# A change to a kernel

A Trainium2 kernel in Tile for eight cores. Each change is traced through the code before it is run; then its result is given, and at the end why.

## The inputs

From the reference program:

~~~python
D_MODEL = 1024
BATCH = 1
SEQ = 1024
DEPTH = 1
FOX_HEADS = 8
FOX_HEAD_DIM = 64
FOX_WIDTH = FOX_HEADS * FOX_HEAD_DIM
Q_BLOCK = 128
GLA_HEADS = 4
GLA_KEY_DIM = 64
GLA_VAL_DIM = 128
GLA_K_WIDTH = GLA_HEADS * GLA_KEY_DIM
GLA_V_WIDTH = GLA_HEADS * GLA_VAL_DIM
GLA_GATE_RANK = 16
GLA_TAU = 16.0
GLA_CHUNK = 64
POOL_WINDOWS = (2, 4, 8, 16)
POOL_GROUPS = len(POOL_WINDOWS)
POOL_GROUP_DIM = 128
POOL_WIDTH = POOL_GROUPS * POOL_GROUP_DIM
N_BRANCHES = 3
RMS_EPS = 1e-6
IN_SPLITS = (FOX_WIDTH, FOX_WIDTH, FOX_WIDTH, FOX_HEADS,
             GLA_K_WIDTH, GLA_K_WIDTH, GLA_V_WIDTH, GLA_GATE_RANK,
             POOL_WIDTH,
             FOX_WIDTH, GLA_V_WIDTH, POOL_WIDTH,
             N_BRANCHES * D_MODEL)
IN_WIDTH = sum(IN_SPLITS)
kernel_name = 'hybrid_fox_gla_pool_gated_block'
_drawn_inputs = setup_float32
def setup_float32(seed: int = 0) -> dict:
    key = jax.random.key(0)
    ks = jax.random.split(key, 18)
    f32 = jnp.float32
    def nrm(k, shape, std):
        return jax.random.normal(k, shape, f32) * std
    return {
        'x': nrm(ks[0], (BATCH, SEQ, D_MODEL), 1.0),
        'c': nrm(ks[1], (BATCH, D_MODEL), 1.0),
        'w_ada': nrm(ks[2], (DEPTH, D_MODEL, 3 * D_MODEL), 0.5 * D_MODEL ** -0.5),
        'b_ada': nrm(ks[3], (DEPTH, 3 * D_MODEL), 0.01),
        'g_pre': 1.0 + nrm(ks[4], (DEPTH, D_MODEL), 0.1),
        'g_post': 1.0 + nrm(ks[5], (DEPTH, D_MODEL), 0.1),
        'w_in': nrm(ks[6], (DEPTH, D_MODEL, IN_WIDTH), D_MODEL ** -0.5),
        'b_forget': 2.0 + nrm(ks[7], (DEPTH, FOX_HEADS), 0.5),
        'w_gla_gate': nrm(ks[8], (DEPTH, GLA_GATE_RANK, GLA_K_WIDTH), GLA_GATE_RANK ** -0.5),
        'b_gla_gate': nrm(ks[9], (DEPTH, GLA_K_WIDTH), 0.1),
        'g_gla_norm': 1.0 + nrm(ks[10], (DEPTH, GLA_V_WIDTH), 0.1),
        'w_pool': nrm(ks[11], (DEPTH, POOL_GROUPS, POOL_GROUP_DIM, POOL_GROUP_DIM), POOL_GROUP_DIM ** -0.5),
        'pool_scale': 1.0 + nrm(ks[12], (DEPTH, POOL_WIDTH), 0.1),
        'w_br_fox': nrm(ks[13], (DEPTH, FOX_WIDTH, D_MODEL), FOX_WIDTH ** -0.5),
        'w_br_gla': nrm(ks[14], (DEPTH, GLA_V_WIDTH, D_MODEL), GLA_V_WIDTH ** -0.5),
        'w_br_pool': nrm(ks[15], (DEPTH, POOL_WIDTH, D_MODEL), POOL_WIDTH ** -0.5),
        'w_out': nrm(ks[16], (DEPTH, D_MODEL, D_MODEL), D_MODEL ** -0.5),
    }
def setup_float32(seed=0):
    import zlib
    import numpy as np
    out = dict(_drawn_inputs(seed))
    spreads = {}
    factors = {'b_ada': 4.411, 'b_gla_gate': 5.77, 'g_gla_norm': 2.82, 'pool_scale': 3.156}
    for name, (base, spread) in spreads.items():
        noise = np.random.default_rng([zlib.crc32(name.encode()), seed]).standard_normal(out[name].shape)
        drawn = base * np.exp(spread * noise) if base else spread * noise
        out[name] = jnp.asarray(drawn.astype(out[name].dtype))
    for name, factor in factors.items():
        out[name] = (out[name] * factor).astype(out[name].dtype)
    return out
def setup_inputs():
    return {k: jnp.asarray(v).astype(jnp.bfloat16) for k, v in setup_float32(0).items()}
~~~

## The kernel

This version passes the check below.

~~~python
import numpy as np
import ml_dtypes
from contextlib import ExitStack
import concourse.bass as bass
from concourse import mybir
from concourse.libnrt import get_dma_mask_from_physical
from concourse.replica_groups import PhysicalAddress, logical_to_physical_core_id
BF = mybir.dt.bfloat16
F32 = mybir.dt.float32
ACTF = mybir.ActivationFunctionType
ALU = mybir.AluOpType
AX = mybir.AxisListType
GROUPS = [list(range(8))]
HEAD = ("core_a", "core_b")
ALLAX = ("core_a", "core_b", "hbm")
O_FQ, O_FK, O_FV, O_FF = 0, 512, 1024, 1536
O_GQ, O_GK, O_GV, O_LR = 1544, 1800, 2056, 2568
O_PU = 2584
O_ZF, O_ZG, O_ZP = 3096, 3608, 4120
O_M = 4632
def input_shard_spec():
    return {
        "x": (None, ALLAX, None),
        "w_ada": (None, None, ALLAX),
        "b_ada": (None, ALLAX),
        "b_forget": (None, ALLAX),
        "w_gla_gate": (None, None, HEAD),
        "b_gla_gate": (None, HEAD),
        "g_gla_norm": (None, HEAD),
        "w_pool": (None, HEAD, None, "hbm"),
        "pool_scale": (None, ALLAX),
    }
def _consts():
    idx = np.arange(128)
    ident = np.eye(128, dtype=np.float32)
    mask_s = np.where(idx[None, :] > idx[:, None], -1e30, 0.0)
    mask_t = mask_s.T
    tri = (idx[:, None] <= idx[None, :]).astype(np.float32)
    ones = np.ones((128, 128), np.float32)
    sel = np.zeros((128, 3, 128), np.float32)
    for k, r in enumerate((5, 6, 7)):
        sel[r, k, :] = 1.0
    cb = np.concatenate([ident, mask_s, mask_t, tri, ones, sel.reshape(128, 384)], axis=1)
    cf = np.concatenate([tri, ones, ident[:, :8]], axis=1)
    bands = np.zeros((4, 128, 2, 144), np.float32)
    for g, w in enumerate((2, 4, 8, 16)):
        tp = idx[:, None]
        t = np.arange(144)[None, :]
        win = ((t - w < tp) & (tp <= t)).astype(np.float32)
        eye = (tp == t).astype(np.float32)
        bands[g, :, 0] = win / np.minimum(t + 1, w) - eye
        bands[g, :, 1] = win / w - eye
    b16 = ml_dtypes.bfloat16
    return cb.astype(b16), cf.astype(np.float32), bands.reshape(4 * 128, 288).astype(b16)
def kernel(tc, ins, outs):
    nc = tc.nc
    out = outs[0]
    x, w_in = ins["x"], ins["w_in"]
    cb_np, cf_np, band_np = _consts()
    cb_d = nc.inline_tensor(cb_np, name="cb_const")
    cf_d = nc.inline_tensor(cf_np, name="cf_const")
    band_d = nc.inline_tensor(band_np, name="band_const")
    half_d = nc.inline_tensor(np.repeat(np.arange(2, dtype=np.float32), 64).reshape(128, 1), name="half_const")
    ET = mybir.EngineType
    V, A, G = nc.vector, nc.scalar, nc.gpsimd
    with (
        tc.sbuf_pool(name="const", bufs=1) as cp,
        tc.psum_pool(name="psm", bufs=8) as psm,
        ExitStack() as st,
    ):
        st.enter_context(tc.manual_schedule(engines={ET.Activation, ET.DVE, ET.PE, ET.SP, ET.Pool}))
        def small():
            return psm.tile([128, 512], F32, name="small")
        rows = cp.tile([8, 128], BF, name="rows")
        rows2 = cp.tile([11, 128], BF, name="rows2")
        cols = cp.tile([128, 8], BF, name="cols")
        cols2 = cp.tile([128, 11], BF, name="cols2")
        c_col, gpre, bada = cols[:], cols2[:, 0:8], cols2[:, 8:11]
        cb = cp.tile([128, 8 * 128], BF, name="cb")
        ident = cp.tile([128, 128], BF, name="ident")
        cf = cp.tile([128, 264], F32, name="cf")
        band = cp.tile([128, 2, 144], BF, name="band")
        bfor = cp.tile([128, 1], BF, name="bfor")
        bgla = cp.tile([128, 1], BF, name="bgla")
        ggla = cp.tile([128, 1], BF, name="ggla")
        pscale = cp.tile([64, 1], BF, name="pscale")
        wgate = cp.tile([16, 128], BF, name="wgate")
        wpool = cp.tile([128, 64], BF, name="wpool")
        halfc = cp.tile([64, 1], F32, name="halfc")
        ident = ident[:]
        mask_s = cb[:, 128:256]
        mask_t = cb[:, 256:384]
        tri = cb[:, 384:512]
        ones = cb[:, 512:640]
        wh = cp.tile([128, 8, 512], BF, name="wh")
        wn = cp.tile([128, 8, 273], BF, name="wn")
        wpu = cp.tile([128, 8, 128], BF, name="wpu")
        wpuT = cp.tile([128, 8, 128], BF, name="wpuT")
        hT = cp.tile([128, 8, 1024], BF, name="hT")
        hT_own = cp.tile([128, 8, 128], BF, name="hT_own")
        hT_half = cp.tile([128, 8, 512], BF, name="hT_half")
        nat = cp.tile([128, 8, 192], BF, name="nat")
        gvn = cp.tile([128, 4, 128], BF, name="gvn")
        lrn = cp.tile([128, 4, 16], BF, name="lrn")
        lrT = cp.tile([16, 512], BF, name="lrT")
        wbr = cp.tile([128, 3, 4, 1024], BF, name="wbr")
        oga = [cp.tile([128, 4, 128], BF, name=f"oga{b}") for b in range(3)]
        gall = cp.tile([128, 8, 128], BF, name="gall")
        og_src = cp.tile([128, 8, 128], BF, name="og_src")
        sall = cp.tile([64, 8, 128], F32, name="sall")
        macc = cp.tile([128, 8, 128], BF, name="macc")
        x_own = cp.tile([128, 1024], BF, name="x_own")
        wmp = st.enter_context(tc.sbuf_pool(name="wmp", bufs=3, reuse_waits="tile"))
        wp = st.enter_context(tc.sbuf_pool(name="work", bufs=1, reuse_waits="tile"))
        def f4(name):
            return wp.tile([128, 1024], F32, name=name, tag="f4", bufs=4)
        def tmp(name):
            return wp.tile([128, 1024], BF, name=name, tag="tmp", bufs=3)
        def big16(name):
            return wmp.tile([128, 8, 1024], BF, name=name, tag="big16")
        hr = big16("hr")[:].rearrange("p (a b) c -> p a (b c)", a=4).rearrange("p a (r f) -> p a r f", r=8)
        wada = wp.tile([128, 8, 384], BF, name="wada", tag="ada")
        gpost = wp.tile([128, 1024], BF, name="gpost")
        def wcols(dst, off, n):
            nc.sync.dma_start(
                out=dst,
                in_=w_in[0, :, bass.ds(off, n)].rearrange("(k p) c -> p k c", p=128),
                allow_slow_non_contiguous=True,
            )
        nc.sync.dma_start(out=x_own[:], in_=x[0])
        A.dma_start(out=ident, in_=cb_d[:, 0:128])
        G.dma_start(out=rows[0:8, :], in_=ins["c"][0, :].rearrange("(k p) -> k p", p=128))
        nc.sync.dma_start(out=wada[:], in_=ins["w_ada"][0].rearrange("(k p) c -> p k c", p=128))
        G.dma_start(out=rows2[0:8, :], in_=ins["g_pre"][0, :].rearrange("(k p) -> k p", p=128))
        G.dma_start(out=rows2[8:11, :], in_=ins["b_ada"][0, :].rearrange("(s p) -> s p", p=128))
        A.preload_act_table_set("natural_log_exp_and_others")
        eps = cp.tile([128, 1], F32, name="eps")
        wz = cp.tile([128, 512], BF, name="wz")
        modc = cp.tile([128, 8, 3], F32, name="modc")
        G.memset(eps[:], 1e-6)
        V.memset(wz[:], 0.0)
        cc1 = ExitStack()
        cc = cc1.enter_context(tc.collective(replica_groups=GROUPS, shared_outs=[modc[:]] + [hr[:, q] for q in range(4)], sems=5))
        pid = nc.partition_id()
        head = pid // 2
        half = pid % 2
        wcols(wh[:, :, 0:64], O_ZF + pid * 64, 64)
        wcols(wh[:, :, 64:128], O_ZP + pid * 64, 64)
        nc.sync.dma_start(out=wpool[:], in_=ins["w_pool"][0, 0])
        wcols(wpu[:], O_PU + head * 128, 128)
        e_c = cp.tile([128, 8], F32, name="e_c")
        r_c = cp.tile([128, 8], F32, name="r_c")
        sc = cp.tile([128, 8], BF, name="sc")
        mcol = cp.tile([128, 3], F32, name="mcol")
        acol = cp.tile([128, 8], F32, name="acol")
        ssq = cp.tile([128, 2], F32, name="ssq")
        ssq1 = cp.tile([128, 1], F32, name="ssq1")
        rstd = cp.tile([128, 1], F32, name="rstd")
        lnt = cp.tile([128, 1], F32, name="lnt")
        eps4 = cp.tile([128, 1], F32, name="eps4")
        modf = modc[:].rearrange("p r s -> p (r s)")
        def warm(n):
            for k in range(n):
                nc.tensor.matmul(small()[:], wz[:, 0:128], wz[:], start=True, stop=True)
        qa = wp.tile([128, 1024], BF, name="qa")
        ka = wp.tile([128, 1024], BF, name="ka")
        ff = cp.tile([128, 8], F32, name="ff")
        sgn = cp.tile([128, 1], F32, name="sgn")
        zer = cp.tile([128, 8], F32, name="zer")
        lfx = cp.tile([128, 8], F32, name="lfx")
        gsc = cp.tile([128, 1], F32, name="gsc")
        bglaf = cp.tile([128, 1], F32, name="bglaf")
        nbgla = cp.tile([128, 1], F32, name="nbgla")
        bforf = cp.tile([128, 1], F32, name="bforf")
        pscf = cp.tile([64, 1], F32, name="pscf")
        G.memset(sgn[0:64, :], -1.0 / 16)
        G.memset(sgn[64:128, :], 1.0 / 16)
        G.memset(zer[:], 0.0)
        G.memset(lfx[:], 0.0)
        G.memset(eps4[:], 4e-6)
        warm(7)
        junk = f4("junk")
        xn = cp.tile([128, 1024], BF, name="xn")
        xT = [cp.tile([128, 512], BF, name=f"xT{q}") for q in range(2)]
        A.activation(junk[:, 0:512], x_own[:, 0:512], ACTF.Square, accum_out=ssq[:, 0:1])
        V.scalar_tensor_tensor(junk[:, 512:1024], x_own[:, 512:1024], 1.0, x_own[:, 512:1024], ALU.mult, ALU.mult, accum_out=ssq[:, 1:2])
        V.tensor_tensor(ssq1[:], ssq[:, 0:1], ssq[:, 1:2], ALU.add)
        A.activation(lnt[:], ssq1[:], ACTF.Ln, scale=1.0 / 1024, bias=eps[:])
        A.activation(rstd[:], lnt[:], ACTF.Exp, scale=-0.5)
        p_c = psm.tile([128, 8], BF, name="small")
        nc.tensor.transpose(p_c[:], rows[:], ident[0:8, 0:8])
        V.tensor_copy(cols[:], p_c[:])
        A.activation(e_c[:], c_col, ACTF.Exp, scale=-1.0)
        V.tensor_scalar(xn[:], x_own[:], rstd[:], None, ALU.mult)
        p_t = [psm.tile([128, 4, 128], F32, name="small") for q in range(2)]
        for k in range(8):
            nc.tensor.matmul(p_t[k // 4][:, k % 4, :], xn[:, k * 128:(k + 1) * 128], ident, start=True, stop=True)
        V.tensor_copy(xT[0][:], p_t[0][:].rearrange("p k t -> p (k t)"))
        A.copy(xT[1][:], p_t[1][:].rearrange("p k t -> p (k t)"))
        V.tensor_scalar(e_c[:], e_c[:], 1.0, None, ALU.add)
        V.reciprocal(r_c[:], e_c[:])
        V.tensor_tensor(sc[:], r_c[:], c_col, ALU.mult)
        p_c2 = psm.tile([128, 11], BF, name="small")
        nc.tensor.transpose(p_c2[:], rows2[:], ident[0:11, 0:11])
        V.tensor_copy(cols2[:], p_c2[:])
        warm(1)
        psm_mod = small()
        for s in range(3):
            for k in range(8):
                nc.tensor.matmul(psm_mod[:, s:s + 1], wada[:, k, s * 128:(s + 1) * 128], sc[:, k:k + 1], start=(k == 0), stop=(k == 7))
        warm(3)
        V.tensor_tensor(mcol[:], psm_mod[:, 0:3], bada, ALU.add)
        inc = {}
        for q in (0, None, 1, 2, 3):
            if q is None:
                inc[4] = cc.remote_dma_broadcast_einops(modc[:], mcol[:], remote_sem=cc.sems[4], repeat="R p f -> S p R f")
            else:
                inc[q] = cc.remote_dma_broadcast_einops(hr[:, q], xT[q // 2][:, (q % 2) * 256:(q % 2 + 1) * 256], remote_sem=cc.sems[q], repeat="R p f -> S p R f")
        cc.wait_inc(cc.sems[4], inc[4], acquire=[modc[:]])
        for q in range(4):
            cc.wait_inc(cc.sems[q], inc[q], acquire=[hr[:, q]])
        cc1.close()
        cc2 = ExitStack()
        cc = cc2.enter_context(tc.collective(replica_groups=GROUPS, shared_outs=[sall[:], oga[0][:], oga[1][:], gall[:]], sems=4))
        p_w = [psm.tile([128, 4, 128], F32, name="small") for q in range(2)]
        for k in range(8):
            nc.tensor.matmul(p_w[k // 4][:, k % 4, :], wpu[:, k, :], ident, start=True, stop=True)
        V.tensor_copy(wpuT[:, 0:4, :], p_w[0][:])
        A.copy(wpuT[:, 4:8, :], p_w[1][:])
        warm(2)
        p_wp = small()
        for k in range(8):
            nc.tensor.matmul(p_wp[:, k * 64:(k + 1) * 64], wpuT[:, k, :], wpool[:], start=True, stop=True)
        A.copy(wn[:, :, 0:64], p_wp[:].rearrange("p (k c) -> p k c", k=8))
        wcols(wn[:, :, 64:128], O_FV + pid * 64, 64)
        wcols(wn[:, :, 128:129], O_FF + pid, 1)
        wcols(wh[:, :, 128:192], O_FQ + pid * 64, 64)
        wcols(wh[:, :, 192:256], O_FK + pid * 64, 64)
        nc.sync.dma_start(out=bfor[:], in_=ins["b_forget"][:, :].to_broadcast([128, 1]))
        wcols(wn[:, :, 257:273], O_LR, 16)
        wcols(wn[:, :, 129:257], O_GV + head * 128, 128)
        nc.sync.dma_start(out=wgate[:, 0:64], in_=ins["w_gla_gate"][0])
        nc.sync.dma_start(out=wgate[:, 64:128], in_=ins["w_gla_gate"][0])
        nc.sync.dma_start(out=bgla[0:64, :], in_=ins["b_gla_gate"][0, :].unsqueeze(1))
        nc.sync.dma_start(out=bgla[64:128, :], in_=ins["b_gla_gate"][0, :].unsqueeze(1))
        nc.sync.dma_start(out=cf[:], in_=cf_d[:])
        nc.sync.dma_start(out=cb[:], in_=cb_d[:])
        wcols(wh[:, :, 256:320], O_GQ + head * 64, 64)
        wcols(wh[:, :, 320:384], O_GK + head * 64, 64)
        wcols(wh[:, :, 384:512], O_ZG + head * 128, 128)
        landed = []
        scr = cp.tile([1, 32], BF, name="scr")
        def big_load(dst, src, probe):
            n = len(landed)
            if n >= 3:
                nc.sync.dma_start(out=scr[0:1, n:n + 1], in_=landed[n - 3])
            nc.sync.dma_start(out=dst, in_=src)
            landed.append(probe)
        wms = {}
        def load_wm(b):
            wms[b] = big16("wm")
            c0 = O_M + (2, 0, 1)[b] * 1024
            for k in range(0, 8, 2):
                big_load(wms[b][:, k:k + 2, :], w_in[0, k * 128:(k + 2) * 128, c0:c0 + 1024].rearrange("(k p) c -> p k c", p=128), wms[b][0:1, k, 0:1])
        load_wm(0)
        nc.sync.dma_start(out=band[:], in_=band_d[bass.ds(head * 128, 128), :].rearrange("p (a b) -> p a b", a=2))
        nc.sync.dma_start(out=pscale[:], in_=ins["pool_scale"][0, :].unsqueeze(1))
        nc.sync.dma_start(out=ggla[:], in_=ins["g_gla_norm"][0, :].unsqueeze(1))
        nc.sync.dma_start(out=halfc[:], in_=half_d[bass.ds(half * 64, 64), :])
        load_wm(1)
        load_wm(2)
        for b in range(3):
            w = ins[("w_br_pool", "w_br_fox", "w_br_gla")[b]][0].rearrange("(j p) d -> p j d" if b == 2 else "(p j) d -> p j d", j=4)
            for j in range(0, 4, 2):
                big_load(wbr[:, b, j:j + 2], w[:, j:j + 2], wbr[0:1, b, j, 0:1])
        big_load(gpost[:], ins["g_post"][:, :].to_broadcast([128, 1024]), gpost[0:1, 0:1])
        warm(3)
        V.scalar_tensor_tensor(acol[:], modf[:, 8:16], 1.0, gpre, ALU.add, ALU.mult)
        for k in range(8):
            src = hr[:, k // 2, :, (k % 2) * 128:(k % 2 + 1) * 128]
            dst = hT[:, k, :].rearrange("p (r t) -> p r t", r=8)
            if k in (3, 7):
                A.activation(dst, src, ACTF.Identity, scale=acol[:, k:k + 1], bias=modf[:, k:k + 1])
            else:
                V.tensor_scalar(dst, src, acol[:, k:k + 1], modf[:, k:k + 1], ALU.mult, ALU.add)
        for k in range(8):
            G.tensor_copy(hT_half[:, k, :], hT[:, k, bass.ds(half * 512, 512)])
        V.tensor_copy(hT_own[:], hT[:, :, bass.ds(pid * 128, 128)])
        gcol = cp.tile([128, 8], BF, name="gcol")
        G.tensor_copy(gcol[:], modf[:, 16:24])
        G.tensor_copy(bforf[:], bfor[:])
        G.memset(qa[64:96, :], 0.0)
        G.memset(qa[64:66, :], 1.0)
        G.memset(ka[64:96, :], 0.0)
        G.memset(ka[96:97, :], 1.0)
        G.memset(nat[:, :, 128:192], 1.0)
        G.memset(og_src[:], 0.0)
        G.tensor_copy(bglaf[:], bgla[:])
        G.tensor_scalar(nbgla[:], bgla[:], -1.0, None, ALU.mult)
        G.tensor_copy(pscf[:], pscale[:])
        G.tensor_copy(gsc[:], ggla[:])
        def proj(c0, c1, h, src=None):
            ps = small()
            for k in range(8):
                mv = hT[:, k, h * 512:(h + 1) * 512] if src is None else src[:, k, :]
                nc.tensor.matmul(ps[0:c1 - c0, :], wh[:, k, c0:c1], mv, start=(k == 0), stop=(k == 7))
            return ps
        p_z = [small(), small()]
        for kq in range(4):
            for h in range(2):
                for k in range(2 * kq, 2 * kq + 2):
                    nc.tensor.matmul(p_z[h][:], wh[:, k, 0:128], hT[:, k, h * 512:(h + 1) * 512], start=(k == 0), stop=(k == 7))
        szp = wp.tile([64, 1024], BF, name="szp")[:]
        szf = wp.tile([64, 1024], BF, name="szf")[:]
        A.preload_act_table_set("silu_and_others")
        for h in range(2):
            A.activation(szp[:, h * 512:(h + 1) * 512], p_z[h][64:128, :], ACTF.Silu)
            A.activation(szf[:, h * 512:(h + 1) * 512], p_z[h][0:64, :], ACTF.Silu)
        A.preload_act_table_set("natural_log_exp_and_others")
        def nat_pair(t):
            ps = small()
            for i in range(2):
                for k in range(8):
                    nc.tensor.matmul(ps[:, i * 129:(i + 1) * 129], hT[:, k, (t + i) * 128:(t + i + 1) * 128], wn[:, k, 0:129], start=(k == 0), stop=(k == 7))
            psv = ps[:, 0:258].rearrange("p (i c) -> p i c", i=2)
            V.tensor_copy(ff[:, t:t + 2], psv[:, :, 128])
            A.copy(nat[:, t:t + 2, 0:128], psv[:, :, 0:128])
        def gv_pair(t):
            ps = small()
            for i in range(2):
                for k in range(8):
                    nc.tensor.matmul(ps[:, i * 144:(i + 1) * 144], hT_half[:, k, (t + i) * 128:(t + i + 1) * 128], wn[:, k, 129:273], start=(k == 0), stop=(k == 7))
            psv = ps[:, 0:288].rearrange("p (i c) -> p i c", i=2)
            V.tensor_copy(lrn[:, t:t + 2, :], psv[:, :, 128:144])
            A.copy(gvn[:, t:t + 2, :], psv[:, :, 0:128])
        fill_ps = {}
        tg = wp.tile([128, 3, 8, 128], BF, name="tg", tag="ada")
        def fill_mm(b, q):
            ps = fill_ps[b, q] = small()
            for e in range(4):
                col = (q * 4 + e) * 128
                for k in range(8):
                    nc.tensor.matmul(ps[:, e * 128:(e + 1) * 128], wms[b][:, k, col:col + 128], hT_own[:, k, :], start=(k == 0), stop=(k == 7))
        def fill_out(b, q, eng=None):
            dst, src = tg[:, b, q * 4:(q + 1) * 4, :], fill_ps[b, q][:].rearrange("p (a b) -> p a b", a=4)
            if eng is A:
                A.copy(dst, src)
            else:
                V.tensor_copy(dst, src)
        def fqk(h):
            hs = slice(h * 512, (h + 1) * 512)
            p_fqk = proj(128, 256, h)
            A.mul(qa[0:64, hs], p_fqk[0:64, :], 0.125)
            A.copy(ka[0:64, hs], p_fqk[64:128, :])
        for t in range(0, 8, 2):
            nat_pair(t)
        fa = cp.tile([128, 8], F32, name="fa")
        fm = cp.tile([128, 8], F32, name="fm")
        lf = cp.tile([128, 8], F32, name="lf")
        A.activation(fa[:], ff[:], ACTF.Abs, bias=bforf[:])
        A.activation(fa[:], fa[:], ACTF.Exp, scale=-1.0)
        A.activation(fa[:], fa[:], ACTF.Ln, bias=1.0)
        V.tensor_scalar(fm[:], ff[:], bforf[:], 0.0, ALU.add, ALU.min)
        V.tensor_tensor(lf[:], fm[:], fa[:], ALU.subtract)
        V.tensor_tensor_scan(lfx[:, 1:8], lf[:, 0:7], zer[:, 0:7], 0.0, ALU.add, ALU.add)
        gv_pair(0)
        gv_pair(2)
        p_f = small()
        nc.tensor.matmul(p_f[:, 0:8], cf[:, 0:128], lf[:], start=True, stop=False)
        nc.tensor.matmul(p_f[:, 0:8], cf[:, 128:256], lfx[:], start=False, stop=True)
        hl = cp.tile([128, 8, 2], BF, name="hl")
        V.tensor_scalar(hl[:, :, 0], p_f[:, 0:8], -1.0, None, ALU.mult)
        V.scalar_tensor_tensor(hl[:, :, 1], p_f[:, 0:8], -1.0, hl[:, :, 0], ALU.mult, ALU.subtract)
        p_lr = psm.tile([16, 4, 128], BF, name="small")
        for c in range(4):
            nc.tensor.transpose(p_lr[:, c, :], lrn[:, c, :], ident)
        V.tensor_copy(lrT[:], p_lr[:].rearrange("p c t -> p (c t)"))
        nm = cp.tile([128, 8], BF, name="nm")
        nm2 = cp.tile([128, 4, 2], F32, name="nm2")
        def s_pass(i):
            w = (i + 1) * 128
            for hh, h in enumerate(range(0, w, 512)):
                ps = small()
                e = min(w, h + 512)
                diag = e == w
                nc.tensor.matmul(ps[:, 0:e - h], qa[0:66, i * 128:(i + 1) * 128], ka[0:66, h:e], start=True, stop=not diag, skip_group_check=True)
                if diag:
                    nc.tensor.matmul(ps[:, w - 128 - h:w - h], ident, mask_s, start=False, stop=True, skip_group_check=True)
                dst = nm[:, i:i + 1] if i < 4 else nm2[:, i - 4, hh:hh + 1]
                V.tensor_reduce(dst, ps[:, 0:e - h], AX.X, ALU.max, negate=True)
        def nm_row(h):
            p_nm = small()
            for i in range(4):
                nc.tensor.matmul(p_nm[0:1, i * 128:(i + 1) * 128], nm[:, 4 * h + i:4 * h + i + 1], ident, start=True, stop=True)
            A.copy(qa[96:97, h * 512:(h + 1) * 512], p_nm[0:1, :])
        pT = [wp.tile([128, 1024 - j * 128], BF, name=f"pT{j}") for j in range(8)]
        def st_pass(j, h):
            lo = j * 128
            a, e = max(lo, h * 512), (h + 1) * 512
            ps = small()
            diag = a == lo
            nc.tensor.matmul(ps[:, 0:e - a], ka[0:97, lo:lo + 128], qa[0:97, a:e], start=True, stop=not diag, skip_group_check=True)
            if diag:
                nc.tensor.matmul(ps[:, 0:128], ident, mask_t, start=False, stop=True, skip_group_check=True)
            A.activation(pT[j][:, a - lo:e - lo], ps[:, 0:e - a], ACTF.Exp)
        for h in range(2):
            p_hl = small()
            for i in range(4):
                nc.tensor.matmul(p_hl[0:2, i * 128:(i + 1) * 128], hl[:, 4 * h + i, :], ident, start=True, stop=True)
            A.copy(ka[64:66, h * 512:(h + 1) * 512], p_hl[0:2, :])
        p_gl = small()
        nc.tensor.matmul(p_gl[:], wgate[:], lrT[:], start=True, stop=True)
        ga = f4("ga")[:, 0:512]
        gm = f4("gm")[:, 0:512]
        A.activation(ga, p_gl[:], ACTF.Abs, bias=bglaf[:])
        A.activation(gm, p_gl[:], ACTF.Relu, scale=-1.0, bias=nbgla[:])
        A.activation(ga, ga, ACTF.Exp, scale=-1.0)
        A.activation(ga, ga, ACTF.Ln, bias=1.0)
        fqk(0)
        p_qk = proj(256, 384, 0, hT_half)
        cum = f4("cum")[:, 0:512].rearrange("p (a b) -> p a b", a=4)
        V.tensor_tensor_scan(cum.rearrange("p a b -> p (a b)"), gm, ga, 0.0, ALU.add, ALU.add)
        rel = f4("rel")[:, 0:512].rearrange("p (a b) -> p a b", a=4)
        relf = rel.rearrange("p a b -> p (a b)")
        V.tensor_tensor(rel, cum, cum[:, :, 63:64].to_broadcast([128, 4, 128]), ALU.subtract)
        V.tensor_scalar(relf, relf, -1280.0, 1280.0, ALU.max, ALU.min)
        dif = cp.tile([64, 4, 4], F32, name="dif")
        dec = cp.tile([64, 4, 4], F32, name="dec")
        last = cum[0:64, :, 127]
        mid = cum[0:64, :, 63]
        G.tensor_copy(dif[:, 0, 0:1], cum[0:64, 0, 127:128])
        G.tensor_tensor(dif[:, 0, 1:4], cum[0:64, 1:4, 127], cum[0:64, 0:3, 127], ALU.subtract)
        G.tensor_tensor(dif[:, 1, :], last, mid, ALU.subtract)
        G.tensor_copy(dif[:, 2, 0:1], cum[0:64, 0, 63:64])
        G.tensor_tensor(dif[:, 2, 1:4], cum[0:64, 1:4, 63], cum[0:64, 0:3, 127], ALU.subtract)
        G.tensor_copy(dif[:, 3, :], mid)
        for i in range(4):
            s_pass(i)
        A.activation(relf, relf, ACTF.Exp, scale=sgn[:])
        A.activation(dec[:], dif[:], ACTF.Exp, scale=-1.0 / 16)
        qq = wp.tile([64, 512], BF, name="qq")
        kk = wp.tile([64, 512], BF, name="kk")
        V.tensor_tensor(kk[:], p_qk[64:128, :], relf[64:128, :], ALU.mult)
        V.scalar_tensor_tensor(qq[:], p_qk[0:64, :], 0.125, relf[0:64, :], ALU.mult, ALU.mult)
        fqk(1)
        nm_row(0)
        p_kt = psm.tile([128, 4, 64], BF, name="small")
        for c in range(4):
            nc.tensor.transpose(p_kt[:, c, :], kk[:, c * 128:(c + 1) * 128], cb[0:64, 0:64])
        kkn = wp.tile([128, 4, 64], BF, name="kkn")
        V.tensor_copy(kkn[:], p_kt[:])
        s_pass(4)
        s_pass(5)
        p_zg = proj(384, 512, 0, hT_half)
        zgr = wp.tile([128, 512], BF, name="zgr")
        A.copy(zgr[:], p_zg[:])
        p_u = small()
        for c in range(4):
            nc.tensor.matmul(p_u[0:64, c * 128:(c + 1) * 128], kkn[:, c, :], gvn[:, c, :], start=True, stop=True)
        ub = f4("ub")[0:64, 0:512].rearrange("p (a b) -> p a b", a=4)
        V.tensor_tensor(ub, p_u[0:64, :].rearrange("p (a b) -> p a b", a=4), dec[:, 1, :].unsqueeze(2).to_broadcast([64, 4, 128]), ALU.mult)
        for c in range(1, 4):
            V.scalar_tensor_tensor(ub[:, c, :], ub[:, c - 1, :], dec[:, 0, c:c + 1], ub[:, c, :], ALU.mult, ALU.add)
        inc_s = cc.remote_dma_broadcast_einops(sall[:], ub[:, 3, :], remote_sem=cc.sems[3], repeat="R p f -> S p R f")
        for j in range(4):
            st_pass(j, 0)
        s_pass(6)
        s_pass(7)
        V.tensor_tensor(nm[:, 4:8], nm2[:, :, 0], nm2[:, :, 1], ALU.min)
        op_s = tmp("op_s")[0:64, :]
        for h in range(2):
            p_d = small()
            for i in range(4 * h, 4 * h + 4):
                o = (i % 4) * 128
                nc.tensor.matmul(p_d[0:64, o:o + 128], nat[:, i, 0:64], band[:, min(i, 1), 0:128], start=(o == 0), stop=True, skip_group_check=True)
                if i:
                    nc.tensor.matmul(p_d[0:64, o:o + 16], nat[:, i - 1, 0:64], band[:, min(i - 1, 1), 128:144], start=False, stop=True, skip_group_check=True)
            A.activation(op_s[:, h * 512:(h + 1) * 512], p_d[0:64, :], ACTF.Identity, scale=pscf[:])
        p_sc = small()
        for c in range(4):
            nc.tensor.matmul(p_sc[:, c * 128:(c + 1) * 128], kk[:, c * 128:(c + 1) * 128], qq[:, c * 128:(c + 1) * 128], start=True, stop=True)
        scm = tmp("scm")[:, 0:512].rearrange("p (a b) -> p a b", a=4)
        V.tensor_tensor(scm, p_sc[:].rearrange("p (a b) -> p a b", a=4), tri.unsqueeze(1).to_broadcast([128, 4, 128]), ALU.mult)
        sb = wp.tile([64, 3, 128], BF, name="sb")
        V.tensor_tensor(sb[:], ub[:, 0:3, :], dec[:, 2, 1:4].unsqueeze(2).to_broadcast([64, 3, 128]), ALU.mult)
        V.tensor_tensor(szp, op_s, szp, ALU.mult)
        pat = dict(rearrange="R (p j) (S t) -> S (R p) j t", sizes={"j": 4, "t": 128})
        inc_p = cc.remote_dma_broadcast_einops(oga[0][:], szp, remote_sem=cc.sems[0], **pat)
        cc.wait_inc(cc.sems[3], inc_s, acquire=[sall[:]])
        fill_mm(0, 0)
        nm_row(1)
        fill_out(0, 0)
        for j in range(8):
            st_pass(j, 1)
        sin = cp.tile([64, 1, 128], F32, name="sin")
        sin3 = wp.tile([64, 4, 128], BF, name="sin3")
        V.tensor_scalar(sin[:], sall[:, bass.ds(head * 2, 1), :], halfc[:], None, ALU.mult)
        V.tensor_tensor(sin3[:], sin[:].to_broadcast([64, 4, 128]), dec[:, 3, :].unsqueeze(2).to_broadcast([64, 4, 128]), ALU.mult)
        rl = f4("rl")
        rl0 = f4("rl0")[0:64, :]
        ft1 = tmp("ft1")[0:64, :]
        def pv(h):
            js = range(4 * h + 4)
            hs = slice(h * 512, (h + 1) * 512)
            p_pv = small()
            for j in js:
                a, e = max(j * 128, h * 512), (h + 1) * 512
                nc.tensor.matmul(p_pv[:, a - h * 512:], nat[:, j, 64:192], pT[j][:, a - j * 128:e - j * 128], start=(j == 0), stop=(j == js[-1]), skip_group_check=True)
            A.activation(rl[64:128, hs], p_pv[64:128, :], ACTF.Ln)
            A.activation(rl0[:, hs], rl[64:128, hs], ACTF.Exp, scale=-1.0)
            V.tensor_tensor(ft1[:, hs], p_pv[0:64, :], rl0[:, hs], ALU.mult)
        pv(0)
        fill_mm(0, 1)
        wout = big16("wout")
        for h in range(2):
            for k in range(0, 8, 4):
                big_load(wout[:, k:k + 4, h * 512:(h + 1) * 512], ins["w_out"][0, k * 128:(k + 4) * 128, h * 512:(h + 1) * 512].rearrange("(k p) d -> p k d", p=128), wout[0:1, k, h * 512:h * 512 + 1])
        fill_out(0, 1)
        pv(1)
        V.tensor_tensor(szf, ft1, szf, ALU.mult)
        inc_f = cc.remote_dma_broadcast_einops(oga[1][:], szf, remote_sem=cc.sems[1], **pat)
        p_og = small()
        for c in range(4):
            nc.tensor.matmul(p_og[:, c * 128:(c + 1) * 128], gvn[:, c, :], scm[:, c, :], start=(c == 0), stop=False, skip_group_check=True)
        for c in range(1, 4):
            nc.tensor.matmul(p_og[:, c * 128:(c + 1) * 128], sb[:, c - 1, :], qq[:, c * 128:(c + 1) * 128], start=False, stop=False, skip_group_check=True)
        for c in range(4):
            nc.tensor.matmul(p_og[:, c * 128:(c + 1) * 128], sin3[:, c, :], qq[:, c * 128:(c + 1) * 128], start=False, stop=True, skip_group_check=True)
        osq = tmp("osq")[:, 0:512]
        grs = f4("grs")[:, 0:512]
        gt1 = tmp("gt1")[:, 0:512]
        A.activation(osq, p_og[:], ACTF.Square)
        fill_mm(1, 0)
        fill_out(1, 0)
        p_ss = small()
        nc.tensor.matmul(p_ss[:], ones, osq, start=True, stop=True)
        A.activation(grs, p_ss[:], ACTF.Ln, scale=1.0 / 128, bias=eps[:])
        A.activation(grs, grs, ACTF.Exp, scale=-0.5)
        V.scalar_tensor_tensor(gt1, p_og[:], gsc[:], grs, ALU.mult, ALU.mult)
        fill_mm(1, 1)
        fill_out(1, 1)
        A.preload_act_table_set("silu_and_others")
        A.activation(zgr[:], zgr[:], ACTF.Silu)
        V.tensor_tensor(og_src[:, bass.ds(half * 4, 4), :], gt1.rearrange("p (c t) -> p c t", c=4), zgr[:].rearrange("p (c t) -> p c t", c=4), ALU.mult)
        inc_g = cc.remote_dma_broadcast_einops(gall[:], og_src[:].rearrange("p s t -> p (s t)"), remote_sem=cc.sems[2], rearrange="R p (S t) -> S p R t", sizes={"t": 128})
        cc.wait_inc(cc.sems[0], inc_p, acquire=[oga[0][:]])
        cc.wait_inc(cc.sems[1], inc_f, acquire=[oga[1][:]])
        cc.wait_inc(cc.sems[2], inc_g, acquire=[gall[:]])
        cc2.close()
        G.tensor_copy(oga[2][:].unsqueeze(1), gall[:].rearrange("p (h u) t -> p u h t", u=2)[:, bass.ds(pid // 4, 1), :, :])
        A.activation(tg[:, 0], tg[:, 0], ACTF.Tanh, scale=0.5)
        A.activation(tg[:, 1], tg[:, 1], ACTF.Tanh, scale=0.5)
        fill_mm(2, 0)
        fill_out(2, 0)
        fill_mm(2, 1)
        fill_out(2, 1)
        A.activation(tg[:, 2], tg[:, 2], ACTF.Tanh, scale=0.5)
        A.preload_act_table_set("natural_log_exp_and_others")
        gg = f4("gg")
        for h in range(2):
            hs = slice(h * 512, (h + 1) * 512)
            pg = small()
            for k in range(4):
                nc.tensor.matmul(pg[:, k * 128:(k + 1) * 128], gcol[:, 4 * h + k:4 * h + k + 1].to_broadcast([128, 128]), ident, start=True, stop=True)
            V.tensor_tensor(gg[:, hs], pg[:], gpost[:, hs], ALU.mult)
        ytmp = tmp("ytmp")[:].rearrange("p (a b) -> p a b", a=8)
        for b in range(3):
            for q in range(2):
                ps = small()
                for e in range(4):
                    dt = q * 4 + e
                    for j in range(4):
                        nc.tensor.matmul(ps[:, e * 128:(e + 1) * 128], wbr[:, b, j, dt * 128:(dt + 1) * 128], oga[b][:, j, :], start=(j == 0), stop=(j == 3))
                sl = slice(q * 4, q * 4 + 4)
                dst = macc if b == 0 else ytmp
                V.scalar_tensor_tensor(dst[:, sl, :], tg[:, b, sl, :], 1.0, ps[:].rearrange("p (a b) -> p a b", a=4), ALU.add, ALU.mult)
                if b:
                    V.tensor_tensor(macc[:, sl, :], ytmp[:, sl, :], macc[:, sl, :], ALU.add)
        mT = macc
        oss = cp.tile([128, 3], F32, name="oss")
        os1 = cp.tile([128, 1], F32, name="os1")
        ors = cp.tile([128, 1], F32, name="ors")
        junk2 = wp.tile([128, 512], BF, name="junk2")
        ft = f4("ft")
        p_out = [small() for q in range(3)]
        cuts = [(0, 512), (512, 896), (896, 1024)]
        for q, (a, e) in enumerate(cuts):
            for k in range(8):
                nc.tensor.matmul(p_out[q][:, 0:e - a], mT[:, k, :], wout[:, k, a:e], start=(k == 0), stop=(k == 7))
        for q, (a, e) in enumerate(cuts):
            A.activation(junk2[:, 0:e - a], p_out[q][:, 0:e - a], ACTF.Square, scale=1.0 / 32, accum_out=oss[:, q:q + 1])
            if q < 1:
                V.tensor_tensor(ft[:, a:e], p_out[q][:, 0:e - a], gg[:, a:e], ALU.mult)
        V.tensor_scalar(os1[:], oss[:, 0:1], oss[:, 1:2], oss[:, 2:3], ALU.add, ALU.add)
        A.activation(ors[:], os1[:], ACTF.Ln, bias=eps4[:])
        A.activation(ors[:], ors[:], ACTF.Exp, scale=-0.5)
        V.tensor_tensor(ft[:, 512:896], p_out[1][:, 0:384], gg[:, 512:896], ALU.mult)
        V.tensor_tensor(ft[:, 896:1024], p_out[2][:, 0:128], gg[:, 896:1024], ALU.mult)
        fin = wp.tile([128, 1024], BF, name="fin")
        for q in range(4):
            qs = slice(q * 256, (q + 1) * 256)
            V.scalar_tensor_tensor(fin[:, qs], ft[:, qs], ors[:], x_own[:, qs], ALU.mult, ALU.add)
        every = big16("every")
        with tc.collective(replica_groups=GROUPS, shared_outs=[every[:]], sems=4) as cc:
            recv = cc.sems
            for arm in tc.SwitchCoreId([ET.Pool, ET.SP], n=128):
                rank = arm.logical % 8
                base = arm.logical - rank
                home = [PhysicalAddress.from_phys(logical_to_physical_core_id(base + r, arm.node_id_4), node_id=arm.node_id_4) for r in range(8)]
                masks = [get_dma_mask_from_physical(home[r].phys, home[0].phys) for r in range(8)]
                total = sum(bin(m).count("1") for m in masks[1:])
                for q in range(4):
                    if rank == 0:
                        cc.wait_entry_barrier(synchronizes=[every[:]])
                        break
                    cc.remote_dma(every[:, rank, q * 256:(q + 1) * 256], fin[:, q * 256:(q + 1) * 256], remote_sem=recv[q], pid=home[0].pnc, routing_id=home[0].rid, dma_engine_mask=masks[rank])
                if rank == 0:
                    nc.sync.dma_start(out=out[0, 0:128, 0:512], in_=fin[:, 0:512])
                    nc.sync.dma_start(out=out[0, 0:128, 512:1024], in_=fin[:, 512:1024])
                    for q in range(4):
                        qs = slice(q * 256, (q + 1) * 256)
                        cc.wait_inc(recv[q], total, acquire=[every[:, 1:8, qs]])
                        nc.sync.dma_start(out=out[0, 128:1024, qs].rearrange("(r p) d -> p r d", p=128), in_=every[:, 1:8, qs])
~~~

## The check

Each version is built for the chip and then run in the instruction-level simulator with its race detector on. The run must end, and the outputs must be finite and agree with the reference within bounds. A version can fail by a data race, a semaphore race, a deadlock, NaN or inf, wrong values, a read of memory that it has not written, or a refusal by the build. The simulator fills memory that was never written with NaN and refuses most reads of bytes that still belong to an earlier tile. Tile gives a tile its slot at its first write; tiles of one tag take their slots in the order in which the code first writes them, while other ready work may be reordered; a deadlock over slots is found when the kernel is built.

## Change 1, to the kernel above

~~~diff
--- before.py
+++ after.py
@@ -269,17 +269,17 @@
         nc.sync.dma_start(out=halfc[:], in_=half_d[bass.ds(half * 64, 64), :])
         load_wm(1)
         load_wm(2)
+        big_load(gpost[:], ins["g_post"][:, :].to_broadcast([128, 1024]), gpost[0:1, 0:1])
         for b in range(3):
             w = ins[("w_br_pool", "w_br_fox", "w_br_gla")[b]][0].rearrange("(j p) d -> p j d" if b == 2 else "(p j) d -> p j d", j=4)
             for j in range(0, 4, 2):
                 big_load(wbr[:, b, j:j + 2], w[:, j:j + 2], wbr[0:1, b, j, 0:1])
-        big_load(gpost[:], ins["g_post"][:, :].to_broadcast([128, 1024]), gpost[0:1, 0:1])
-        warm(3)
+        warm(1)
         V.scalar_tensor_tensor(acol[:], modf[:, 8:16], 1.0, gpre, ALU.add, ALU.mult)
         for k in range(8):
             src = hr[:, k // 2, :, (k % 2) * 128:(k % 2 + 1) * 128]
             dst = hT[:, k, :].rearrange("p (r t) -> p r t", r=8)
-            if k in (3, 7):
+            if k in (3,):
                 A.activation(dst, src, ACTF.Identity, scale=acol[:, k:k + 1], bias=modf[:, k:k + 1])
             else:
                 V.tensor_scalar(dst, src, acol[:, k:k + 1], modf[:, k:k + 1], ALU.mult, ALU.add)
@@ -335,9 +335,11 @@
             A.copy(gvn[:, t:t + 2, :], psv[:, :, 0:128])
         fill_ps = {}
         tg = wp.tile([128, 3, 8, 128], BF, name="tg", tag="ada")
-        def fill_mm(b, q):
-            ps = fill_ps[b, q] = small()
-            for e in range(4):
+        def fill_mm(b, q, es=range(4)):
+            if 0 in es:
+                fill_ps[b, q] = small()
+            ps = fill_ps[b, q]
+            for e in es:
                 col = (q * 4 + e) * 128
                 for k in range(8):
                     nc.tensor.matmul(ps[:, e * 128:(e + 1) * 128], wms[b][:, k, col:col + 128], hT_own[:, k, :], start=(k == 0), stop=(k == 7))
@@ -394,15 +396,15 @@
                 nc.tensor.matmul(p_nm[0:1, i * 128:(i + 1) * 128], nm[:, 4 * h + i:4 * h + i + 1], ident, start=True, stop=True)
             A.copy(qa[96:97, h * 512:(h + 1) * 512], p_nm[0:1, :])
         pT = [wp.tile([128, 1024 - j * 128], BF, name=f"pT{j}") for j in range(8)]
+        fill0 = G.to_reg(0.0)
         def st_pass(j, h):
             lo = j * 128
             a, e = max(lo, h * 512), (h + 1) * 512
             ps = small()
-            diag = a == lo
-            nc.tensor.matmul(ps[:, 0:e - a], ka[0:97, lo:lo + 128], qa[0:97, a:e], start=True, stop=not diag, skip_group_check=True)
-            if diag:
-                nc.tensor.matmul(ps[:, 0:128], ident, mask_t, start=False, stop=True, skip_group_check=True)
+            nc.tensor.matmul(ps[:, 0:e - a], ka[0:97, lo:lo + 128], qa[0:97, a:e], start=True, stop=True)
             A.activation(pT[j][:, a - lo:e - lo], ps[:, 0:e - a], ACTF.Exp)
+            if a == lo:
+                G.affine_select(pT[j][:, 0:128], pT[j][:, 0:128], pattern=[[1, 128]], compare_op=ALU.is_ge, fill=fill0, base=0, channel_multiplier=-1)
         for h in range(2):
             p_hl = small()
             for i in range(4):
@@ -443,6 +445,15 @@
         V.tensor_tensor(kk[:], p_qk[64:128, :], relf[64:128, :], ALU.mult)
         V.scalar_tensor_tensor(qq[:], p_qk[0:64, :], 0.125, relf[0:64, :], ALU.mult, ALU.mult)
         fqk(1)
+        op_s = tmp("op_s")[0:64, :]
+        for h in range(2):
+            p_d = small()
+            for i in range(4 * h, 4 * h + 4):
+                o = (i % 4) * 128
+                nc.tensor.matmul(p_d[0:64, o:o + 128], nat[:, i, 0:64], band[:, min(i, 1), 0:128], start=(o == 0), stop=True, skip_group_check=True)
+                if i:
+                    nc.tensor.matmul(p_d[0:64, o:o + 16], nat[:, i - 1, 0:64], band[:, min(i - 1, 1), 128:144], start=False, stop=True, skip_group_check=True)
+            A.activation(op_s[:, h * 512:(h + 1) * 512], p_d[0:64, :], ACTF.Identity, scale=pscf[:])
         nm_row(0)
         p_kt = psm.tile([128, 4, 64], BF, name="small")
         for c in range(4):
@@ -467,15 +478,6 @@
         s_pass(6)
         s_pass(7)
         V.tensor_tensor(nm[:, 4:8], nm2[:, :, 0], nm2[:, :, 1], ALU.min)
-        op_s = tmp("op_s")[0:64, :]
-        for h in range(2):
-            p_d = small()
-            for i in range(4 * h, 4 * h + 4):
-                o = (i % 4) * 128
-                nc.tensor.matmul(p_d[0:64, o:o + 128], nat[:, i, 0:64], band[:, min(i, 1), 0:128], start=(o == 0), stop=True, skip_group_check=True)
-                if i:
-                    nc.tensor.matmul(p_d[0:64, o:o + 16], nat[:, i - 1, 0:64], band[:, min(i - 1, 1), 128:144], start=False, stop=True, skip_group_check=True)
-            A.activation(op_s[:, h * 512:(h + 1) * 512], p_d[0:64, :], ACTF.Identity, scale=pscf[:])
         p_sc = small()
         for c in range(4):
             nc.tensor.matmul(p_sc[:, c * 128:(c + 1) * 128], kk[:, c * 128:(c + 1) * 128], qq[:, c * 128:(c + 1) * 128], start=True, stop=True)
@@ -487,9 +489,17 @@
         pat = dict(rearrange="R (p j) (S t) -> S (R p) j t", sizes={"j": 4, "t": 128})
         inc_p = cc.remote_dma_broadcast_einops(oga[0][:], szp, remote_sem=cc.sems[0], **pat)
         cc.wait_inc(cc.sems[3], inc_s, acquire=[sall[:]])
-        fill_mm(0, 0)
+        fill_mm(0, 0, (0, 1))
         nm_row(1)
+        fill_mm(0, 0, (2, 3))
         fill_out(0, 0)
+        gg = wp.tile([128, 1024], F32, name="gg")
+        for h in range(2):
+            hs = slice(h * 512, (h + 1) * 512)
+            pg = small()
+            for k in range(4):
+                nc.tensor.matmul(pg[:, k * 128:(k + 1) * 128], gcol[:, 4 * h + k:4 * h + k + 1].to_broadcast([128, 128]), ident, start=True, stop=True)
+            V.tensor_tensor(gg[:, hs], pg[:], gpost[:, hs], ALU.mult)
         for j in range(8):
             st_pass(j, 1)
         sin = cp.tile([64, 1, 128], F32, name="sin")
@@ -556,16 +566,9 @@
         fill_out(2, 1)
         A.activation(tg[:, 2], tg[:, 2], ACTF.Tanh, scale=0.5)
         A.preload_act_table_set("natural_log_exp_and_others")
-        gg = f4("gg")
-        for h in range(2):
-            hs = slice(h * 512, (h + 1) * 512)
-            pg = small()
-            for k in range(4):
-                nc.tensor.matmul(pg[:, k * 128:(k + 1) * 128], gcol[:, 4 * h + k:4 * h + k + 1].to_broadcast([128, 128]), ident, start=True, stop=True)
-            V.tensor_tensor(gg[:, hs], pg[:], gpost[:, hs], ALU.mult)
         ytmp = tmp("ytmp")[:].rearrange("p (a b) -> p a b", a=8)
-        for b in range(3):
-            for q in range(2):
+        for q in range(2):
+            for b in range(3):
                 ps = small()
                 for e in range(4):
                     dt = q * 4 + e
@@ -584,8 +587,9 @@
         ft = f4("ft")
         p_out = [small() for q in range(3)]
         cuts = [(0, 512), (512, 896), (896, 1024)]
-        for q, (a, e) in enumerate(cuts):
-            for k in range(8):
+        for q, ks in ((0, range(4)), (1, range(4)), (0, range(4, 8)), (1, range(4, 8)), (2, range(8))):
+            a, e = cuts[q]
+            for k in ks:
                 nc.tensor.matmul(p_out[q][:, 0:e - a], mT[:, k, :], wout[:, k, a:e], start=(k == 0), stop=(k == 7))
         for q, (a, e) in enumerate(cuts):
             A.activation(junk2[:, 0:e - a], p_out[q][:, 0:e - a], ACTF.Square, scale=1.0 / 32, accum_out=oss[:, q:q + 1])
~~~

### Trace

1. Hunks in order.
 - (a) The `gpost` load moves ahead of the `wbr` loads on SP; `warm(3)` becomes `warm(1)`; `hT` slice k=7 moves from ScalarE to VectorE.
 - (b) `fill_mm` gains `es`, so one PSUM tile may be filled by two calls.
 - (c) `fill0 = G.to_reg(0.0)`; `st_pass` loses the `mask_t` matmul and gains a GpSimd `affine_select` on `pT[j][:, 0:128]`.
 - (d) The `op_s` block moves up behind `fqk(1)`; tag `tmp`, two `small` banks.
 - (e) `fill_mm(0, 0)` is split around `nm_row(1)`.
 - (f) `gg` moves up and leaves tag `f4` for its own `wp` tile.
 - (g) The branch loop becomes q outer, b inner.
 - (h) The `p_out` matmuls are interleaved by k halves.

2. Hunk (a), the probes. Three `load_wm` calls make 12 entries. `gpost` is n=12, and its probe reads `landed[9]`. The six `wbr` loads are n=13..18; the first reads `landed[10]`, and n=15 reads `landed[12]`, which is `gpost[0:1, 0:1]`, already the target of an issued load. `wout` takes n=19..22, with the last probe on `landed[19]`. `scr` has 32 columns, so the indices fit.
 Can SP stall before `gpost`? `load_wm(2)` takes the slot of `hr` (three buffers: `hr`, wm0, wm1), so it waits for the eight `hT` instructions. Those need only `hr`, `acol` and `modf`, all fed by the first collective and VectorE. None needs a later SP load. The k=7 `V.tensor_scalar` has two [128,1] fp32 scalars of one dtype, computing the same scale*x+shift as the activation did. `warm` only writes scratch banks.

3. Hunk (b) and (e). First call, `es=(0, 1)`: `0 in es` makes the tile and columns 0:256 are completed, each e running k=0..7 with its own start and stop. `nm_row(1)` then opens another `small` bank. The second call, `es=(2, 3)`, finds 0 absent, picks `fill_ps[0, 0]` and fills 256:512.
 Does a later start damage the finished columns? The Trainium skill's PSUM page says a first matmul clears bits, not data, across the bank, and nothing accumulates on columns 0:256 again. `fill_out(0, 0)` comes after both halves. Other callers use `range(4)`, containing 0. Two tiles of eight are held across `nm_row(1)`; its `A.copy` needs only its own matmuls, so no slot cycle arises.

4. Hunk (c), polarity. The `pT[j]` partition is key s and the column is query t inside the diagonal block. The affine value is 0 + t - s; `is_ge` keeps t >= s and fills zero for t < s. The removed `mask_t` was `mask_s.T`; `mask_s[p, f]` is -1e30 where f > p, so `mask_t[p, f]` is -1e30 where f < p, that is t < s. Both remove the same triangle.
 Which calls select? h=0: j=0..3 have a=lo. h=1: j=0 has a=512, lo=0, no select; j=4 has a=lo=512; j=7 has a=lo=896, width 128. Every one of the eight diagonal blocks is selected exactly once, at columns 0:128, where its Exp wrote `0:e - a` with e-a at least 128.

5. Can the unmasked Exp overflow? The exponent is q·k/8 - F_s - max_t, where rows 64:66 of `ka` hold -F in two pieces and row 96 of `qa` the negated maximum. The maximum still includes the diagonal term q_t·k_t/8 - F_t, and `s_pass` keeps `mask_s`. For s > t the excess is F_t - F_s plus a difference of scores, at most 127 steps of softplus(-(ff+b)). `b_forget` is 2.0 plus 0.5 noise over eight heads, so about 1.2 at the low end; `ff` has a spread near 1, giving about 0.35 a step and roughly 45 over the block. Scores add several units. About e^55 is far below the fp32 and bf16 limit near e^88. The value is finite and then replaced by zero, so neither the denominators nor the products see it.

6. Ordering and legality of the select. `pT` is SBUF bf16, so GpSimd may reach it; input and output are the same region, one partition per lane. ScalarE writes, GpSimd rewrites, and the PE reads in `pv`: all are tile accesses, so Tile emits the waits. `fill0` is made on the Pool engine before the first use and holds 0.0. The printed lines do not show the signature of `affine_select`; the keywords are self-consistent.
 Does the Pool queue close a cycle? The h=0 selects follow `inc_s` in program order and need only `nm_row(0)`, earlier on PE and ScalarE. The h=1 selects follow the wait on `sems[3]`, which every core feeds before its own wait. They precede `inc_f`, which needs `pv(1)`, which needs them: a forward chain.

7. Hunk (d). The block reads `nat` (written by the four `nat_pair` calls), `band` (loaded after `load_wm(0)`) and `pscf` (GpSimd copy). All writers stand earlier in the code. The tag `tmp` is still first written as op_s, scm, ft1, osq, gt1, ytmp, so `osq` still follows `op_s`, whose last reader is the `szp` product. The `p_d` banks are drained by ScalarE, and `p_qk` is released by the `kk` and `qq` multiplies already queued on VectorE.

8. Hunk (f), data. `gcol` is written by GpSimd before use. `gpost` lands after wm2 and needs nothing later than step 2 showed, so VectorE waiting there cannot block its own supplier. The broadcast operand and `ident` are unchanged.
 Tag `f4` now runs junk, ga, gm, cum, rel, ub, rl, rl0, grs, ft; `ft` takes `ub`'s slot. The last readers of `ub` are the `sb` product and the broadcast, both ahead of `cc2.close()` and of `ft`'s write in the code.

9. Hunk (f), space. `gg` adds 4096 bytes a partition. Constants with 32-byte padding: large tiles 99232, 37 small tiles 1184, total 100416. `wmp`: 3 x 16384 = 49152. `work` before: f4 16384, tmp 6144, ada 6144, gpost 2048, qa and ka 4096, szp and szf 4096, pT 9216, qq and kk 2048, kkn 512, zgr 1024, sb 768, sin3 1024, junk2 1024, fin 2048, total 56576; with `gg` 60672. The sum is 210240. The Trainium skill's SBUF page gives about 208 KiB usable, leaving about 2,600 bytes. It fits, with small margin; any further reservation is not printed.

10. Hunk (g). For q=0: b=0 writes `macc[:, 0:4]`, b=1 and b=2 write `ytmp[:, 0:4]` and add it. Then q=1 does the same for 4:8. Each `ytmp` half is consumed by the add before VectorE overwrites it. All of `tg` and `oga[2]` are produced earlier in the code.

11. Hunk (h). First writes are `p_out[0]`, `[1]`, `[2]`, matching slot order. Banks 0 and 1 hold open groups at once, but in different banks, so `start` at k=0 of one cannot clear the other's bits. Each q sees k=0..7 once, with stop at 7. Squares and products read after completion.

12. Weighing. No certain fault was found. The riskiest new access is the in-place select after an unmasked Exp, closed by `compare_op=ALU.is_ge` with `channel_multiplier=-1` and by the finite bound of step 5. The remaining risk is the margin of about 2,600 bytes for `gg`, which would be a build refusal. The forecast is a pass.

Verdict before the run: it passes the check (chance of passing: 87 in 100).

### Result

The version produced NaN or inf.

~~~text
concourse.bass_interp.WorkerFailure: Worker process crashed during simulation: 7 (exit code 1)
Worker 7 raised bass_rust.NonfiniteError: dt.float32@small_735_set:[[512, 128], [1, 512]]_acted has 86 nonfinite elements, 0.1312255859375%
~~~

## Trying a fix

Worker 7 reports 86 nonfinite elements in the result of an activation over 128 x 512 of a `small` bank; 86/65536 is 0.1312%. The likely line is the Exp in `st_pass`: only `j=0, h=0` and `j=4, h=1` span 512 columns with a diagonal block. The change removed the `mask_t` matmul, so keys s > t enter Exp, while `s_pass` takes its maximum without them. Their excess F_t - F_s grows with s - t; above about 88.7, fp32 Exp gives infinity. A corner triangle of 12 or 13 steps holds 78 or 91 elements, so about 0.76 a step suffices, against step 5's 0.35. `affine_select` comes too late. The repair must bound the exponent before Exp; a minimum on the diagonal block covers all eight calls and keeps the select.

~~~diff
--- before.py
+++ after.py
@@ -403,4 +403,6 @@
             ps = small()
             nc.tensor.matmul(ps[:, 0:e - a], ka[0:97, lo:lo + 128], qa[0:97, a:e], start=True, stop=True)
+            if a == lo:
+                V.tensor_scalar(ps[:, 0:128], ps[:, 0:128], 60.0, None, ALU.min)
             A.activation(pT[j][:, a - lo:e - lo], ps[:, 0:e - a], ACTF.Exp)
             if a == lo:
~~~

Allowed keys have exponents near or below zero, so a cap of 60 leaves them alone; masked ones stay finite at e^60 and become zero in the select. VectorE may rewrite fp32 PSUM in place, and Tile orders matmul, minimum and Exp. The eight new VectorE operations depend only on earlier code and take no space. The remaining risks are a fault in `affine_select` or the `gg` space margin that this failure hid; the build was reached past, so space looks settled. Chance of passing: 86 in 100.

The patched version passed the check.

The run confirms that bounding the diagonal block's exponent before Exp ends the nonfinite result, and the outputs then agree. It does not show which `st_pass` call overflowed, nor prove the other hunks one by one; nothing was run on a chip. The patch cures the overflow and keeps the select, at the price of a VectorE step between matmul and Exp in eight calls. The printed lines show no other Exp left unmasked this way.

## Why change 1 failed

The deciding rule comes from the check and the message: a nonfinite activation result stops the run, even where a later instruction would replace it. Exp must therefore be finite on every element that it evaluates, kept or not.

Before the change, `ident, mask_t` added -1e30 to the future keys in PSUM ahead of Exp, so they became 0 however large their scores were. On a chip the select would overwrite the overflowing entries with `fill0`, rather than multiply them, before `pv` reads `pT`, so only the checker objects. The cap keeps the infinities from being formed, but `pv` would read the same values without it.

The trace in hindsight. Step 5 went wrong. It asked the right question and closed it with "about 0.35 a step and roughly 45 over the block" and "About e^55 is far below" the limit. The 0.35 was an estimate from a low draw of `b_forget` and a guessed spread of `ff`, not a bound: the modulated `hT` adds a shift common to all tokens of a head, and no line limits `ff`.

Over 127 steps, 88.7 needs only about 0.70 a step, or less with a positive score difference. That is twice the guess, on the worst of eight heads, and softplus reaches 0.69 where the gate's logit is 0.

The step's last clause, that denominators and products do not see the values, is true of the dataflow but could not save the run, since an intermediate result counts. Step 12 then took the select as closed by that bound, which is false, and ranked the space margin as the remaining risk, yet the build accepted it. Step 9's byte count recounts correctly.

The wait that step 6 places before the h=1 selects holds no engine by itself; this core's later reads and writes of `sall` wait for the count, and step 6's finding of no cycle stands. The patched version kept `affine_select` with its polarity as step 4 read it, and its outputs agreed with the reference.

To carry over. When a causal mask moves from before Exp to a select after it, bound the unmasked exponent for the worst head over the whole block, or cap it in the code, since the stabilising maximum covers only the kept keys and this check rejects an inf even if it is later overwritten.
